# Hybrid layer: sparse attention, pooling and state-space branches with gated merge

A Trainium2 kernel in Tile, and a series of changes to it. Each change is traced through the code, then its result is given.

`x_prep` RMS-normalises 512 prompt rows and 32 sample rows, transposes them on the Tensor engine against `ident`, and `hsplit` stores each value as a high and a low float32r part in `s.hhi` and `s.hlo`. Each `Unit` takes a slice of a weight matrix loaded by DMA, splits it the same way, and accumulates three products (high·high, low·high, high·low) into a "z" PSUM tile. A consumer then evacuates that tile into "u" or "e" tiles and may append a generator to `s.sides`, and these side generators build the attention, pooling, convolution and state-space branches between the dense units. Tiles of a tag share a fixed number of slots, and Tile derives all semaphores from the reads and writes in the order in which the code traces them.

## The inputs

The reference program's inputs, by name, type and shape:

~~~text
x_prompt: float32 [1, 512, 2048]
x_sample: float32 [8, 4, 2048]
cache_kv: float32 [1, 160, 128, 4, 2, 128]
cache_win: float32 [1, 8, 512, 2, 2, 128]
state_pool: float32 [1, 8, 15, 1024]
state_conv: float32 [1, 8, 3, 1536]
state_ssm: float32 [1, 8, 16, 64, 128]
page_table: int32 [8, 16]
norm_w: float32 [1, 2048]
w_in: float32 [1, 2048, 14376]
qk_gain: float32 [1, 4, 128]
cmp_pe: float32 [1, 2, 32, 128]
cmp_w: float32 [1, 2, 4096, 128]
pool_w: float32 [1, 4, 256, 256]
pool_scale: float32 [1, 1024]
conv_w: float32 [1, 4, 1536]
conv_b: float32 [1, 1536]
dt_bias: float32 [1, 16]
a_log: float32 [1, 16]
d_skip: float32 [1, 16]
mnorm_w: float32 [1, 1024]
w_branch: float32 [1, 3, 1024, 2048]
w_out: float32 [1, 2048, 2048]
~~~

## The kernel

This version passes the check below. Parts that the changes do not touch are left out, as marked.

~~~python
from contextlib import ExitStack
import numpy as np
import concourse.bass as bass
import concourse.tile as tile
from concourse import mybir
F = mybir.dt.float32
R = mybir.dt.float32r
BF = mybir.dt.bfloat16
I32 = mybir.dt.int32
U32 = mybir.dt.uint32
AF = mybir.ActivationFunctionType
OP = mybir.AluOpType
AX = mybir.AxisListType
PSUM = bass.MemoryType.PSUM
NEG = -1.0e30
T = 544
NP = 512
H = 272
DM = 2048
NIN = 14376
C_Q, C_KV, C_NG, C_NZ, C_PU, C_PZ, C_MZ, C_XB, C_DT, C_MG = (
    0, 1024, 2560, 2584, 3608, 4632, 5656, 6680, 8216, 8232)
SC = 128.0 ** -0.5
EPS = 1e-6
USZ = 608
MGA = 24
RATE_SSD = 1.7
RATE_MG = 1.5
BRY = 4
AHEAD = 2
NU = 32
def _blocks():
# ... lines 33 to 68 left out
    pos = np.concatenate([np.arange(512, dtype=f), np.tile(2048 + np.arange(4, dtype=f), 8)])
# ... lines 70 to 99 left out
    d["iota"] = np.tile(np.arange(34, dtype=f), (128, 1))
# ... lines 101 to 108 left out
_A, _D, _U = _blocks()
OFF_A, CST_A = _pack(_A)
OFF_D, CST_D = _pack(_D)
OFF_U, CST_U = _pack(_U)
class Prog:
# ... lines 114 to 118 left out
    def pool(s, name, **kw):
        es = ExitStack()
        s.ctx.push(es)
        return es, es.enter_context(s.tc.tile_pool(name=name, bufs=kw.pop("bufs", 1), **kw))
    def nm(s, p):
        s.n += 1
        return f"{p}{s.n}"
    def U(s, p="u", shape=None):
        return s.up.tile([128, USZ], F, name=s.nm(p), tag="u", bufs=s.NU)
    def A(s, p="a"):
        return s.ps.tile([128, 512], F, name=s.nm(p), tag="a", bufs=4)
    def Z(s, p="z"):
        return s.ps.tile([128, 2, 512], F, name=s.nm(p), tag="z", bufs=2)
    def small(s, w, p="sm"):
        return s.sm.tile([128, 24], F, name=s.nm(p), tag="sm", bufs=24)[:, :w]
    def mm(s, out, l, r, start=True, stop=True, **kw):
        return s.nc.tensor.matmul(out, l, r, start=start, stop=stop, **kw)
    def tr(s, out, in_, k=128):
        return s.nc.tensor.transpose(out, in_, s.c("ident")[:k, :k])
    def c(s, name):
        if name in OFF_A:
            o, w = OFF_A[name]
            return s.cst[:, o:o + w]
        o, w = OFF_D[name]
        return s.cstd[:, o:o + w]
    def cu(s, *names):
        u = s.U("cu")
        o, e = OFF_U[names[0]][0], sum(OFF_U[names[-1]])
        s.nc.sync.dma_start(u[:, :e - o], s.a["cst_u"][:, o:e])
        return [u[:, OFF_U[n][0] - o:sum(OFF_U[n]) - o] for n in names]
    def act(s, out, in_, f=AF.Copy, **kw):
        return s.nc.scalar.activation(out, in_, f, **kw)
    def tt(s, out, a, b, op=OP.mult, eng=None):
        return (eng or s.nc.vector).tensor_tensor(out, a, b, op=op)
    def ts(s, out, a, s1, op0=OP.mult, s2=None, op1=None, eng=None):
# ... lines 154 to 156 left out
        return e.tensor_scalar(out, a, s1, s2, op0=op0, op1=op1)
    def stt(s, out, a, sc, b, op0=OP.mult, op1=OP.mult):
        return s.nc.vector.scalar_tensor_tensor(out, a, sc, b, op0=op0, op1=op1)
    def rsqrt(s, out, ss, scale, tmp, eps=EPS):
        p = out.shape[0]
        s.ts(ss, ss, scale, OP.mult, eps, OP.add)
        s.act(out, ss, AF.Sqrt)
        s.nc.vector.reciprocal(out, out)
        s.tt(tmp, out, out)
        s.tt(tmp, tmp, ss)
        s.ts(tmp, tmp, -0.5, OP.mult, 1.5, OP.add)
        s.tt(out, out, tmp)
    def setup(s):
        nc, a = s.nc, s.a
        _, s.ps = s.pool("ps", space=PSUM)
        _, s.cp0 = s.pool("cst")
        s.cst = s.cp0.tile([128, CST_A.shape[1]], F, name="cst")
        s.sm = s.pool("sm")[1]
# ... lines 175 to 177 left out
        s.rate = 1.0
        dt = lambda n, sh: s.tc.dram_tile(sh, F, name=n)
        s.oT = dt("oT", [8, 128, T])
        s.nzd = dt("nzd", [8, 128, T])
        s.mzd = dt("mzd", [8, 128, T])
        s.brd = dt("brd", [24, 128, T])
        s.mgd = dt("mgd", [48, 128, T])
        s.acd = dt("acd", [16, T])
        s.ckd = [dt(f"ckd{b}", [16, 128, 512]) for b in range(8)]
    def tables(s):
        nc, a = s.nc, s.a
        nc.sync.dma_start(s.cst[:, 128:], a["cst_a"][:, 128:])
        pe = s.U("pe")[:64, :128]
        nc.sync.dma_start(pe, a["cmp_pe"].rearrange("o c l d -> (o c l) d"))
        yield from s.params()
        p = s.A()
        s.tr(p[:, :64], pe, 64)
        s.pe = s.cp0.tile([128, 64], F, name="peT")
        nc.vector.tensor_copy(s.pe, p[:, :64])
        s.late_consts()
        yield
    def params(s):
        nc, a = s.nc, s.a
        prm = s.U("prm")[:, :128]
        r = 0
        for nme, rows in (("norm_w", 16), ("qk_gain", 4), ("pool_scale", 8), ("conv_w", 48),
                          ("conv_b", 12), ("mnorm_w", 8)):
            src = a[nme]
            nc.sync.dma_start(prm[r:r + rows, :], bass.AP(tensor=src.tensor, offset=src.offset,
                                                          ap=[[128, rows], [1, 128]]))
            r += rows
        trineg, sneg = s.cu("trineg", "sneg")
        yield
        p = s.A()
        s.tr(p[:, :96], prm[:96, :], 96)
        s.prm = s.cp0.tile([128, 96], F, name="prmT")
        nc.vector.tensor_copy(s.prm, p[:, :96])
        s.nw = s.prm[:, 0:16]
        s.gain = s.prm[:, 16:20]
        s.cwh = s.cp0.tile([128, 60], F, name="cwh")
        s.ts(s.cwh, s.prm[:, 28:88], 0.5)
        s.mnh = s.cp0.tile([128, 8], F, name="mnh")
        s.ts(s.mnh, s.prm[:, 88:96], 0.5)
        s.psh = s.cp0.tile([128, 8], F, name="psh")
        s.ts(s.psh, s.prm[:, 20:28], 0.5)
        s.zb = s.cp0.tile([128, 256], BF, name="zb")
        nc.gpsimd.memset(s.zb, 0.0)
        s.trib = s.cp0.tile([128, 128], BF, name="trib")
        nc.vector.tensor_copy(s.trib, trineg)
        s.snegb = s.cp0.tile([32, 32], BF, name="snegb")
        nc.vector.tensor_copy(s.snegb, sneg[:32])
        s.identb = s.cp0.tile([128, 128], BF, name="identb")
        nc.vector.tensor_copy(s.identb, s.c("ident"))
        s.identr = s.cp0.tile([128, 128], R, name="identr")
        nc.vector.tensor_copy(s.identr, s.c("ident"))
        yield
    def x_prep(s):
        nc, a = s.nc, s.a
        X, J, W = {}, {}, []
        nw = a["norm_w"]
        row = lambda q, n: bass.AP(tensor=nw.tensor, offset=nw.offset + 512 * q, ap=[[0, n], [1, 512]])
        xs = s.U("xs")
        src = a["x_sample"].rearrange("b j d -> (b j) d")
        for q in range(4):
            nc.sync.dma_start(xs[32 * q:32 * q + 32, :512], src[:, q * 512:q * 512 + 512])
        nc.sync.dma_start(s.cst[:, :128], a["cst_a"][:, :128])
        for i in range(4):
            X[i] = [s.U("x") for _ in range(4)]
            for q in range(4):
                nc.sync.dma_start(X[i][q][:, :512], a["x_prompt"][0, i * 128:i * 128 + 128, q * 512:q * 512 + 512])
            if i == 0:
                w4 = s.U("nw4")
                for q in range(4):
                    nc.sync.dma_start(w4[32 * q:32 * q + 32, :512], row(q, 32))
                mod, = s.cu("mod32")
                for q in range(4):
                    W.append(s.U("nw"))
                    nc.sync.dma_start(W[q][:, :512], row(q, 128))
        yield
        dummy = s.small(1)
        nc.vector.memset(dummy, 1.0)
        s.act(dummy, dummy, AF.Sqrt)
        def square(x, o):
            j = s.U("junk")
            s.act(j[:, :512], x[:, :512], AF.Square, accum_out=o)
        ss = s.small(8)
        square(xs, ss[:, 0:1])
        p = s.A("xss")
        s.mm(p[:, :1], mod, ss[:, 0:1])
        nc.vector.tensor_copy(ss[:, 1:2], p[:, :1])
        s.rsqrt(ss[:, 2:3], ss[:, 1:2], 1.0 / DM, ss[:, 3:4])
        s.stt(xs[:, :512], xs[:, :512], ss[:, 2:3], w4[:, :512])
        p = s.A("xT")
        pv = p.rearrange("p (q e c) -> p e q c", q=4, e=4)
        for e in range(4):
            s.tr(pv[:, e], xs[:, e * 128:e * 128 + 128])
        s.hsplit(p.rearrange("p (k c) -> p k c", k=16), s.hhi[:, :, NP:T], s.hlo[:, :, NP:T])
        def norms(i):
            ss = J[i] = s.small(8)
            for q in range(4):
                square(X[i][q], ss[:, q:q + 1])
        def scale(i):
            ss = J.pop(i)
            nc.vector.tensor_reduce(ss[:, 4:5], ss[:, :4], axis=AX.X, op=OP.add)
            s.rsqrt(ss[:, 5:6], ss[:, 4:5], 1.0 / DM, ss[:, 6:7])
            for q in range(4):
                s.stt(X[i][q][:, :512], X[i][q][:, :512], ss[:, 5:6], W[q][:, :512])
        def turn(i):
            xs = X.pop(i)
            c = slice(i * 128, i * 128 + 128)
            for q in range(4):
                p = s.A("xT")
                for e in range(4):
                    s.tr(p[:, e * 128:e * 128 + 128], xs[q][:, e * 128:e * 128 + 128])
                k = slice(4 * q, 4 * q + 4)
                s.hsplit(p.rearrange("p (e c) -> p e c", e=4), s.hhi[:, k, c], s.hlo[:, k, c])
        for i in range(5):
            if i < 4:
                norms(i)
            if i:
                turn(i - 1)
            if i < 4:
                scale(i)
            yield
    def ids(s, b, i, n):
        t = s.U("pt").bitcast(I32)[0:1]
        s.nc.sync.dma_start(t[:, :n], s.a["page_table"][b:b + 1, i:i + n])
        return t
    def page(s, t, i):
        src = s.a["cache_kv"]
        v = s.nc.sync.value_load(t[0:1, i:i + 1], min_val=0, max_val=src.shape[1] - 1)
        return src[0, bass.ds(v, 1)].rearrange("n t k g d -> (n t) (k g d)")
    def stage_pages(s):
        for b in range(8):
            t = s.ids(b, 0, 16)
            for i in range(16):
                s.nc.sync.dma_start(s.ckd[b][i], s.page(t, i)[:, :512])
                yield
    def rows(s, raw, q, bl, kind, lq):
        nc = s.nc
        b = 2 * q + bl
        if kind > 1:
            t = s.ids(b, 4 * lq, 4)
        for e in range(4):
            if e % 2 == 0:
                u = s.U("kr")
                if kind < 2:
                    src = s.ckd[b].rearrange("i (c l) x -> (i c) l x", l=16)
                    nc.sync.dma_start(u[:, :512].rearrange("p (l x) -> p l x", l=2),
                                      src[:, 4 * lq + e:4 * lq + e + 2, 256 * kind:256 * kind + 256])
            o = 256 * (e % 2)
            if kind > 1:
                nc.sync.dma_start(u[:, o:o + 256], s.page(t, e)[:, 256 * kind:256 * kind + 256])
            raw[bl, e] = (u, o)
    def pace(s, r):
        s.rate = r
    def step(s, n=1):
        for _ in range(n):
            s.sides = [g for g in s.sides if next(g, s) is not s]
    def drive(s, gen):
        for _ in gen:
            s.step()
    def fill(s, units, ld=6, lp=3):
        for i in range(-ld, 0):
            units[i + ld].dma()
            if i + lp >= 0:
                yield
                units[i + lp].prep()
# ... lines 346 to 359 left out
    def dense(s, name, nk, M, mov, load, consumer, pads=None):
        us = [Unit(s, name, nk, M, mov, load, consumer, q, pads) for q in range(nk // 4)]
        for u in us[1:]:
            u.st = us[0].st
        return us
    def w_in_load(s, parts):
        src = s.a["w_in"]
        def load(raw, k0):
            for d0, col, n in parts:
                s.nc.sync.dma_start(raw[:, :, d0:d0 + n], bass.AP(
                    tensor=src.tensor, offset=src.offset + k0 * 128 * NIN + col,
                    ap=[[NIN, 128], [128 * NIN, 8], [1, n]]))
        return load
    def hsplit(s, src, hi, lo):
        s.act(hi, src)
        s.tt(lo, src, hi.bitcast(F), OP.subtract)
    def open_d(s):
        nc = s.nc
        s.d_cm, s.dp = s.pool("dph")
        s.hhi = s.dp.tile([128, 16, T], R, name="hhi")
        s.hlo = s.dp.tile([128, 16, T], R, name="hlo")
        s.cstd = s.dp.tile([128, CST_D.shape[1]], F, name="cstd")
        s.peb = s.dp.tile([128, 256], F, name="peb")
    def late_consts(s):
        (s.cs,), (s.sn,) = s.cu("cos"), s.cu("sin")
        s.nc.sync.dma_start(s.cstd, s.a["cst_d"])
    def hmov(s, k):
        return s.hhi[:, k], s.hlo[:, k]
    def z2(s, ps, M=128):
        return ps[:M, :, :H]
    def u2(s, u, M=128):
        return u[:M, :T].rearrange("p (h c) -> p h c", h=2)
    def ss_acc(s, sq, n, acc, first):
# ... lines 393 to 401 left out
        yield
    def norm_rope(s, raws, acc, gains, todo):
        rs, tmp = s.U("rs"), s.U("rt")
        s.rsqrt(rs[:8, :T], acc[:8, :T], 1.0 / 128, tmp[:8, :T])
# ... lines 406 to 424 left out
    def stage_kv(s):
        nc = s.nc
        s.kv = {}
        s.qT = {}
        s.kv_done = False
        s.ksT = s.dp.tile([128, 2, 2, 32], F, name="ksT")
        s.vsT = s.dp.tile([128, 2, 2, 32], F, name="vsT")
        s.qs = s.dp.tile([128, 4, 4, 32], F, name="qs")
        nc.gpsimd.memset(s.qs, 0.0)
        kacc, qacc = {}, {}
        units = []
        def ev(u, ps):
            s.act(s.u2(u), s.z2(ps))
        def kv_con(t):
            kind, kv, g = t // 4, (t // 2) % 2, t % 2
            def con(ps):
                u = s.kv[t] = s.U("kv")
                ev(u, ps)
                if kv == 0:
                    n = kind * 2 + g
                    if n == 0:
                        kacc[0] = s.U("kacc")
                    sq = s.U("sq")
                    s.act(s.u2(sq), s.z2(ps), AF.Square)
                    s.sides.append(s.ss_acc(sq, n, kacc[0], n == 0))
                elif kind:
                    s.nc.gpsimd.tensor_copy(s.vsT[:, kind - 1, g], u[:, NP:T])
                if t == 11:
                    s.sides.append(s.kv_side(kacc))
            return con
        def q_con(h):
            g = h // 4
            def con(ps):
                u = s.qT[h] = s.U("q")
                ev(u, ps)
                if h % 4 == 0:
                    qacc[g] = s.U("qacc")
                sq = s.U("sq")
                s.act(s.u2(sq), s.z2(ps), AF.Square)
                s.sides.append(s.ss_acc(sq, h % 4, qacc[g], h % 4 == 0))
                if h % 4 == 3:
                    s.sides.append(s.chain(s.q_side(g, qacc), s.attn_p(g), *([s.samp()] if g else [])))
            return con
        for t in range(12):
            units += s.dense("kv", 16, 128, s.hmov, s.w_in_load([(0, C_KV + 128 * t, 128)]), kv_con(t))
        units += s.dense("gd", 16, 48, s.hmov, s.w_in_load([(0, C_NG, 24), (32, C_DT, 16)]), s.gd_con,
                         pads=(24, 32))
        for h in range(8):
            units += s.dense("q", 16, 128, s.hmov, s.w_in_load([(0, C_Q + 128 * h, 128)]), q_con(h))
        return units
    def chain(s, *gens):
        for g in gens:
            yield from g
# ... lines 478 to 484 left out
    def gate_side(s):
        nc = s.nc
        s.gn = s.dp.tile([128, 4, 24], F, name="gn")
        s.gns = s.dp.tile([128, 4, 3], F, name="gns")
# ... lines 489 to 508 left out
    def kv_side(s, kacc):
# ... lines 510 to 512 left out
        yield
        def todo(n):
            kind, g = n // 2, n % 2
            if kind:
# ... lines 517 to 544 left out
        s.kcp = s.dp.tile([128, 64], F, name="kcp")
        s.vc4 = s.dp.tile([128, 2, 128], F, name="vc4")
        ws = {}
        def wl(n):
            if n < 16:
                c, j = divmod(n, 8)
# ... lines 551 to 602 left out
    def q_side(s, g, qacc):
        raws = [(e, s.qT[g * 4 + e]) for e in range(4)]
        yield
        def todo(e):
            for bl in range(2):
                s.nc.gpsimd.tensor_copy(
# ... lines 609 to 611 left out
    def attn_p(s, g):
# ... lines 613 to 625 left out
        E = s.U("cE")
# ... lines 627 to 651 left out
        for e in range(4):
            h = g * 4 + e
            O = s.A("O")
# ... lines 655 to 657 left out
            PP, PT = {}, {}
            def sa(n):
                br, i = us[n]
                L = i * 128 + 128
                S = s.A("S")
# ... lines 663 to 667 left out
                P = s.U("P")
# ... lines 669 to 674 left out
            def sb(n):
                br, i = us[n]
                P = PP.pop(n)
                L = i * 128 + 128
# ... lines 679 to 684 left out
                else:
                    nc.vector.tensor_copy(PT[n][:, :L], t[:, :L])
            def sc(n):
                br, i = us[n]
                pt = PT.pop(n)
# ... lines 690 to 708 left out
    def silu2(s, ps):
        th = s.U("th")
        s.act(s.u2(th), s.z2(ps), AF.Tanh, scale=0.5)
        s.stt(s.u2(th), s.u2(th), 1.0, s.z2(ps), OP.add, OP.mult)
        return th
    def z_units(s, col, dst, name):
        units = []
        for t in range(8):
            def con(ps, t=t):
                th = s.silu2(ps)
                s.nc.sync.dma_start(dst[t], th[:, :T])
            units += s.dense(name, 16, 128, s.hmov, s.w_in_load([(0, col + 128 * t, 128)]), con)
        return units
    def pool_units(s):
        nc, a = s.nc, s.a
        units = []
        sp = a["state_pool"][0].rearrange("b r c -> (b r) c")
        s.spn = {}
        pl, sz, pw = {}, {}, {}
        def u_side(t, u):
            gi = t // 2
            w = 2 << gi
            nc.sync.dma_start(a["o_pool_s"][0, t, 0:11, :], a["state_pool"][0, t, 4:15, :])
            if t % 4 == 0:
                s.spn[0] = s.U("spn")
                nc.sync.dma_start(s.spn[0][:120, :512], sp[:, t * 128:t * 128 + 512])
            yield
            p = s.A("spT")
            s.tr(p[:, :120], s.spn[0][:120, (t % 4) * 128:(t % 4) * 128 + 128], 120)
            s.tr(p[:15, 128:256], u[:, 497:512])
            s.tr(p[:32, 256:384], u[:, NP:T])
            se = s.dp.tile([128, 8, 19], F, name=s.nm("se"), tag="se", bufs=3)
            nc.vector.tensor_copy(se[:, :, :15], p[:, :120].rearrange("p (b r) -> p b r", b=8))
            nc.gpsimd.tensor_copy(se[:, :, 15:], u[:, NP:T].rearrange("p (b j) -> p b j", b=8))
            no = s.dp.tile([32, 256], F, name=s.nm("no"), tag="no", bufs=3)
            s.act(no[:15, :128], p[:15, 128:256])
            s.act(no[:, 128:], p[:32, 256:384])
            nc.sync.dma_start(a["o_pool_p"][0, 0, :, t * 128:t * 128 + 128], no[:15, :128])
            nc.sync.dma_start(a["o_pool_s"][0, :, 11:15, t * 128:t * 128 + 128], no[:, 128:])
            yield
            sp_, ss_ = u, se
            for e in range(gi + 1):
                sh = 1 << e
                n = s.U("ps")
                s.tt(n[:, sh:NP], sp_[:, sh:NP], sp_[:, :NP - sh], OP.add)
                nc.gpsimd.tensor_copy(n[:, :sh], sp_[:, :sh])
                lo = 2 * sh - 1
                m = s.dp.tile([128, 8, 19], F, name=s.nm("se"), tag="se2", bufs=3)
                s.tt(m[:, :, lo:], ss_[:, :, lo:], ss_[:, :, lo - sh:19 - sh], OP.add, eng=nc.gpsimd)
                sp_, ss_ = n, m
                yield
            x = s.U("pl")
            s.stt(x[:, 16:NP], sp_[:, 16:NP], 1.0 / w, u[:, 16:NP], OP.mult, OP.subtract)
            s.tt(x[:, :16], sp_[:, :16], s.c("invc")[:, gi * 16:gi * 16 + 16])
            s.tt(x[:, :16], x[:, :16], u[:, :16], OP.subtract)
            s.stt(x[:, NP:T].rearrange("p (b j) -> p b j", b=8), ss_[:, :, 15:], 1.0 / w,
                  u[:, NP:T].rearrange("p (b j) -> p b j", b=8), OP.mult, OP.subtract)
            hi, lo = s.U("plh"), s.U("pll")
            s.hsplit(x[:, :T], hi.bitcast(R)[:, :T], lo.bitcast(R)[:, :T])
            pl[t] = (hi.bitcast(R), lo.bitcast(R))
            if t % 2:
                wr, wh, wl = s.U("pw"), s.U("pwh"), s.U("pwl")
                nc.sync.dma_start(wr[:, :512].rearrange("p (k d) -> p k d", k=2),
                                  a["pool_w"][0, gi].rearrange("(k p) d -> p k d", p=128))
                s.hsplit(wr[:, :512], wh.bitcast(R)[:, :512], wl.bitcast(R)[:, :512])
                pw[gi] = (wh.bitcast(R), wl.bitcast(R))
            yield
        def z_side(t):
            gi, m = t // 2, t % 2
            yield
            while gi not in pw:
                yield
            wh, wl = pw[gi]
            o = sz.pop(t)
            for hf in range(2):
                c = slice(hf * H, hf * H + H)
                p = s.A("pm")
                n = 0
                for k in range(2):
                    xh, xl = pl[gi * 2 + k]
                    wc = slice(k * 256 + m * 128, k * 256 + m * 128 + 128)
                    for w_, x_ in ((wh, xh), (wl, xh), (wh, xl)):
                        s.mm(p[:, :H], w_[:, wc], x_[:, c], n == 0, n == 5)
                        n += 1
# ... lines 793 to 800 left out
            def con(ps):
                u = s.U("pu")
                s.act(s.u2(u), s.z2(ps))
                s.sides.append(u_side(t, u))
            return con
        def z_con(t):
            def con(ps):
                sz[t] = s.silu2(ps)
                s.sides.append(z_side(t))
            return con
        for gi in range(4):
            for t in (2 * gi, 2 * gi + 1):
                units += s.dense("pu", 16, 128, s.hmov, s.w_in_load([(0, C_PU + 128 * t, 128)]), u_con(t))
            for t in (2 * gi, 2 * gi + 1):
                units += s.dense("pz", 16, 128, s.hmov, s.w_in_load([(0, C_PZ + 128 * t, 128)]), z_con(t))
        return units
    def xbc_units(s):
        nc, a = s.nc, s.a
        units = []
        sc = a["state_conv"][0].rearrange("b r c -> (b r) c")
        ocs = a["o_conv_s"][0].rearrange("b r c -> (b r) c")
        s.xb = {}
        nat = {}
        def side(t, u):
            i, e = t // 4, t % 4
            cs = slice(i * 512, i * 512 + 512)
            if e == 0:
                nat["in"], nat["out"] = s.U("scn"), s.U("nco")
                nc.sync.dma_start(nat["in"][:24, :512], sc[:, cs])
            cc = s.dp.tile([128, 27], F, name=s.nm("cc"), tag="cc", bufs=3)
            ext = s.dp.tile([128, 8, 7], F, name=s.nm("ext"), tag="ext", bufs=3)
            us = u[:, NP:T].rearrange("p (b j) -> p b j", b=8)
            nc.gpsimd.tensor_copy(cc[:, :3], u[:, 509:512])
            nc.gpsimd.tensor_copy(cc[:, 3:].rearrange("p (b j) -> p b j", b=8), us[:, :, 1:])
            nc.gpsimd.tensor_copy(ext[:, :, 3:], us)
            acc = s.U("xb")
            w = lambda j: s.cwh[:, j * 12 + t:j * 12 + t + 1]
            s.ts(acc[:, :NP], u[:, :NP], w(3), OP.mult, s.cwh[:, 48 + t:49 + t], OP.add)
            yield
            p = s.A("scT")
            s.tr(p[:, :24], nat["in"][:24, e * 128:e * 128 + 128], 24)
            s.tr(p[:27, 128:256], cc)
            nc.vector.tensor_copy(ext[:, :, :3], p[:, :24].rearrange("p (b r) -> p b r", b=8))
            s.act(nat["out"][:27, e * 128:e * 128 + 128], p[:27, 128:256])
            if e == 3:
                nc.sync.dma_start(a["o_conv_p"][0, 0, :, cs], nat["out"][:3, :512])
                nc.sync.dma_start(ocs[:, cs], nat["out"][3:27, :512])
            for j in range(3):
                h = 3 - j
                s.stt(acc[:, h:NP], u[:, :NP - h], w(j), acc[:, h:NP], OP.mult, OP.add)
            yield
            av = acc[:, NP:T].rearrange("p (b j) -> p b j", b=8)
            s.ts(av, ext[:, :, 3:], w(3), OP.mult, s.cwh[:, 48 + t:49 + t], OP.add)
            for j in range(3):
                s.stt(av, ext[:, :, j:j + 4], w(j), av, OP.mult, OP.add)
            th = s.U("xth")
            s.act(th[:, :T], acc[:, :T], AF.Tanh)
            s.stt(acc[:, :T], th[:, :T], 1.0, acc[:, :T], OP.add, OP.mult)
            s.xb[t] = acc
            if t == 11:
                s.sides.append(s.ssd())
            yield
        for t in range(12):
            def con(ps, t=t):
                u = s.U("xr")
                s.act(s.u2(u), s.z2(ps))
                s.sides.append(side(t, u))
            units += s.dense("xbc", 16, 128, s.hmov, s.w_in_load([(0, C_XB + 128 * t, 128)]), con)
        return units
    def dt_side(s):
# ... lines 871 to 873 left out
        s.dsk = s.dp.tile([128, 8], F, name="dsk")
# ... lines 875 to 908 left out
        s.dn = s.dp.tile([128, 5, 32], F, name="dn")
# ... lines 910 to 925 left out
        s.acs = s.dp.tile([128, 5, 16], F, name="acs")
        s.eac = s.dp.tile([128, 5, 16], F, name="eac")
        s.dte = s.dp.tile([128, 5, 16], F, name="dte")
        s.dce = s.dp.tile([128, 4, 16], F, name="dce")
        s.dcs = s.dp.tile([128, 8, 8], F, name="dcs")
        s.eaq = s.dp.tile([128, 4], F, name="eaq")
# ... lines 932 to 947 left out
    def h64(s, v, n=8):
        return v.rearrange("p (h d) -> p h d", h=n)
    def hb(s, v, n=8):
        return v[:, :, None].to_broadcast([v.shape[0], n, 64])
    def ssd(s):
        nc, a = s.nc, s.a
        yield
        BT, CT = [s.xb[8], s.xb[9]], [s.xb[10], s.xb[11]]
        St = [s.U("St") for _ in range(2)]
        one = lambda h, n: s.c("ident")[:16, h:h + 1].to_broadcast([16, n])
        for c in range(4):
# ... lines 959 to 985 left out
            ES = {}
            def ld(k):
                E = ES[k] = s.U("E")
                nc.sync.dma_start(E[:, :NP].rearrange("p (e l) -> p e l", e=4),
                                  s.acd[4 * k:4 * k + 4, cs][None].to_broadcast([128, 4, 128]))
            def dec(k):
                E = ES[k]
# ... lines 993 to 999 left out
            def out(k):
                E = ES.pop(k)
# ... lines 1002 to 1047 left out
    def ssd_sample(s, BT, CT, one):
# ... lines 1049 to 1085 left out
        for b in range(8):
            load(b + 2)
            bm = s.dp.tile([32, 256], F, name=s.nm("bm"), tag="bm", bufs=2)
# ... lines 1089 to 1123 left out
        E = s.U("E")
# ... lines 1125 to 1145 left out
    def m_norm(s):
# ... lines 1147 to 1149 left out
        for g in range(2):
            P = [s.A("ms") for _ in range(2)]
# ... lines 1152 to 1165 left out
            for e in range(4):
                t = g * 4 + e
                y = s.xb.pop(t)
                s.stt(y[:, :T], y[:, :T], s.mnh[:, t:t + 1], rs[:, :T])
                nc.sync.dma_start(s.brd[16 + t], y[:, :T])
            yield
    def samp(s):
        nc, a = s.nc, s.a
        oc = s.dp.tile([128, 4, 128], F, name="oc")
        imp = s.dp.tile([128, 34], F, name="imp")
        cnt = s.dp.tile([128, 34], F, name="cnt")
        os_ = s.U("os")
        CI = [(ci, ci // 2, ci % 2) for ci in range(4)]
        todo = []
        for x in range(2):
            todo += [(2 * x + y, 0, lq) for y in range(2) for lq in range(4)]
            todo += [(2 * x + y, 1, lq) for lq in range(4) for y in range(2)]
        todo += [(q, kind, lq) for q in range(4) for kind in (2, 3) for lq in range(4)]
        ready = []
        def need(n=1):
            while todo and len(ready) < AHEAD + n:
                q, kind, lq = todo.pop(0)
                raw = {}
                for bl in range(2):
                    s.rows(raw, q, bl, kind, lq)
                ready.append(raw)
            return ready.pop(0) if n else None
        s.ocT = os_[:, 256:512].rearrange("p (x c) -> p x c", x=2)
        for x in range(2):
            yield from s.samp_cmp(x, imp, CI, need)
        for j0, j1 in ((0, 17), (17, 33)):
            n = j1 - j0
            x, y, z = (s.U("rk")[:, :n * 33].rearrange("p (j i) -> p j i", i=33) for _ in range(3))
            bi = lambda v: v[:, None, :33].to_broadcast([128, n, 33])
            bj = lambda v: v[:, j0:j1, None].to_broadcast([128, n, 33])
            s.tt(x, bi(imp), bj(imp), OP.is_gt)
            s.tt(y, bi(imp), bj(imp), OP.is_equal)
# ... lines 1203 to 1208 left out
        for q in range(4):
            yield from s.samp_group(q, oc, cnt, os_, CI, need)
        with nc.allow_non_contiguous_dma(reason="sample columns"):
            nc.sync.dma_start(s.oT.rearrange("h p t -> p h t")[:, :, NP:T],
                              os_[:, :256].rearrange("p (h t) -> p h t", h=8))
        yield
    def cmp_w(s, c, j):
# ... lines 1216 to 1218 left out
        return w
    def keys4(s, raw, CI, out):
        for ci, bl, g in CI:
            p = s.A("kT")
# ... lines 1223 to 1233 left out
    def samp_cmp(s, x, imp, CI, need):
# ... lines 1235 to 1238 left out
        QW = [s.U("QW") for _ in range(8)]
        W = {j: s.cmp_w(0, j) for j in (0, 4)}
# ... lines 1241 to 1273 left out
        for y in range(2):
            q = 2 * x + y
            S = s.A("cS")
# ... lines 1277 to 1329 left out
        UT = []
        W = {}
# ... lines 1332 to 1364 left out
        for j in range(8):
            w = W.pop(j)
            if j + 2 < 8:
                W[j + 2] = s.cmp_w(1, j + 2)
            for e in range(4):
                l = 4 * (j % 4) + e
                v = UT[l // 2][:, (l % 2) * 256:(l % 2) * 256 + 256].rearrange("p (b h w) -> p h b w", b=8, h=2)[:, j // 4]
                s.mm(p[:, :128].rearrange("p (b w) -> p b w", b=8), w[:, e * 128:e * 128 + 128], v, j == 0 and e == 0, False,
                     skip_group_check=True)
            yield
        for y in range(2):
            v = pgt[:, y].rearrange("p (c h w) -> p h c w", c=4, h=2)[:, 0]
            s.mm(p[:, 64 * y:64 * y + 64].rearrange("p (b w) -> p b w", b=4), s.peb[:, 128:], v, False, y == 1,
                 skip_group_check=True)
        nc.vector.tensor_copy(s.ocT[:, x], p[:, :128])
        yield
    def samp_group(s, q, oc, cnt, os_, CI, need):
        nc, a = s.nc, s.a
        bq = s.dp.tile([128, 33], F, name=s.nm("bq"), tag="bq", bufs=2)
        nk = s.dp.tile([128, 2, 16], F, name=s.nm("nk"), tag="nk", bufs=2)
        wn = {}
        for bl in range(2):
            b = 2 * q + bl
            src = a["cache_win"][0, b].rearrange("t k g d -> t (k g d)")
            dst = a["o_win_s"][0, b].rearrange("t k g d -> t (k g d)")
            for e in range(4):
                u = s.U("wn")
                nc.sync.dma_start(u[:, :NP], src[e * 128:e * 128 + 128])
                lo = 4 if e == 0 else 0
                nc.sync.dma_start(dst[e * 128 + lo - 4:e * 128 + 124], u[lo:, :NP])
                wn[bl, e] = (u, 0)
        p = s.A("bq")
        ql = s.qs[:, q].rearrange("p c w -> p (c w)")
        for br in range(2):
            s.mm(p[:, 64 + 16 * br:80 + 16 * br], ql, s.ksT[:, br, :, 8 * q:8 * q + 8])
        s.tt(nk, p[:, 64:96].rearrange("p (k x) -> p k x", k=2),
             s.c("nkneg")[:, None, :].to_broadcast([128, 2, 16]), OP.add)
        yield
        vn = s.U("vn")
        vx = s.dp.tile([128, 2, 16], F, name=s.nm("vx"), tag="vx", bufs=2)
        for br in range(2):
            nc.gpsimd.tensor_copy(vx[:, br].rearrange("p (g x) -> p g x", g=2), s.vsT[:, br, :, 8 * q:8 * q + 8])
        p = s.A("vn")
        for br in range(2):
            s.tr(p[:16, br * 128:br * 128 + 128], vx[:, br])
        s.act(vn[:16, :256], p[:16, :256])
        yield
        def keyT(raw, got):
            out = []
            yield from s.keys4(raw, CI, out)
            p = s.A("sS")
            for ci, bl, g in CI:
                s.mm(p[32 * ci:32 * ci + 32], s.qs[:, q, ci], out[ci][:, :NP])
            got.append(p)
        def soft(S, br, mx, n):
            sm = s.small(8)
            nc.vector.tensor_reduce(mx[:, n - 1:n], nk[:, br], axis=AX.X, op=OP.max)
            nc.vector.tensor_reduce(mx[:, 7:8], mx[:, :n], axis=AX.X, op=OP.max)
            s.ts(mx[:, 7:8], mx[:, 7:8], -1e29, OP.max, -SC, OP.mult)
            for i, u in enumerate(S):
                s.act(u[:, :NP], u[:, :NP], AF.Exp, bias=mx[:, 7:8], scale=SC, accum_out=sm[:, i:i + 1])
            s.act(nk[:, br], nk[:, br], AF.Exp, bias=mx[:, 7:8], scale=SC, accum_out=sm[:, n - 1:n])
            yield
            nc.vector.tensor_reduce(sm[:, 7:8], sm[:, :n], axis=AX.X, op=OP.add)
            s.ts(sm[:, 7:8], sm[:, 7:8], 1e-30, OP.max)
            nc.vector.reciprocal(sm[:, 7:8], sm[:, 7:8])
            s.tt(sm[:, 7:8], sm[:, 7:8], s.gns[:, q, 1 + br:2 + br])
            yield sm[:, 7:8]
        def values(S, br, raws, scale):
            po = s.A("sO")
            s.mm(po[:, :128], s.zb[:, :128], s.zb[:, :128], True, False, skip_group_check=True)
            p = s.A("nT")
            s.tr(p[:16, :128], nk[:, br])
            nt = s.U("nT")
            s.act(nt[:16, :128], p[:16, :128])
            for n, u in enumerate(S):
                raw = raws(n)
                p = s.A("sP")
                for e in range(4):
                    s.tr(p[:, e * 128:e * 128 + 128], u[:, e * 128:e * 128 + 128])
                pt = s.U("sP")
                if n % 2:
                    s.act(pt[:, :NP], p)
                else:
                    nc.vector.tensor_copy(pt[:, :NP], p)
                yield
                if n == 0:
                    s.mm(po[:, :128], nt[:16, :128], vn[:16, br * 128:br * 128 + 128], False, False,
                         skip_group_check=True)
                for e in range(4):
                    for ci, bl, g in CI:
                        v, c = raw[bl, e]
                        s.mm(po[32 * ci:32 * ci + 32, :128], pt[:, e * 128 + 32 * ci:e * 128 + 32 * ci + 32],
                             v[:, c + g * 128:c + g * 128 + 128], False, n == len(S) - 1 and e == 3,
                             skip_group_check=True)
                yield
            if br:
                s.ts(oc[:, q], po[:, :128], scale)
            else:
                s.stt(oc[:, q], po[:, :128], scale, oc[:, q], OP.mult, OP.add)
# ... lines 1465 to 1471 left out
        for sc in soft([sw], 1, mx, 2):
            yield
        yield from values([sw], 1, lambda n: {k_: (u, 256) for k_, (u, _) in wn.items()}, sc)
        p = s.A("bq")
        r = slice(32 * q, 32 * q + 16)
        s.mm(p[:, :33], s.c("rep")[r], cnt[r, :33])
        nc.vector.tensor_copy(bq, p[:, :33])
        s.ts(nk[:, 0], nk[:, 0], bq[:, 32:33], OP.add)
        mx = s.small(8)
        S = []
        for lq in range(4):
            got = []
            yield from keyT(need(), got)
            u = s.U("sS")
            s.tt(u[:, :NP].rearrange("p (k c) -> p k c", k=8), got[0].rearrange("p (k c) -> p k c", k=8),
                 bq[:, 8 * lq:8 * lq + 8, None].to_broadcast([128, 8, 64]), OP.add)
            nc.vector.tensor_reduce(mx[:, lq:lq + 1], u[:, :NP], axis=AX.X, op=OP.max)
            S.append(u)
            yield
        for sc in soft(S, 0, mx, 5):
            yield
        yield from values(S, 0, lambda n: need(), sc)
        p = s.A("soT")
        s.tr(p[:, :128], oc[:, q])
        for bl in range(2):
            s.tt(os_[:, :256].rearrange("p (g r t) -> p g t r", g=2, r=4)[:, :, (2 * q + bl) * 4:(2 * q + bl) * 4 + 4],
                 p[:, bl * 64:bl * 64 + 64].rearrange("p (g w) -> p g w", g=2)[:, :, :16].rearrange(
                     "p g (j r) -> p g j r", r=4),
                 s.ocT[:, q // 2].rearrange("p (y b g j r) -> p y b g j r", y=2, b=2, g=2, j=4)[:, q % 2, bl], OP.add)
        yield
    def mg_units(s, t0, t1):
        units = []
        for t in range(t0, t1):
            def con(ps, t=t):
                th = s.U("mg")
                s.act(s.u2(th), s.z2(ps), AF.Tanh, scale=0.5)
                s.nc.sync.dma_start(s.mgd[t], th[:, :T])
            units += s.dense("mg", 16, 128, s.hmov, s.w_in_load([(0, C_MG + 128 * t, 128)]), con)
        return units
    def E(s, p="e"):
        return s.ep.tile([128, T], F, name=s.nm(p), tag="e", bufs=s.NE)
    def br_tile(s, t, new):
        nc = s.nc
        x = s.U("bx")
        sc = 1.0
        if t < 8:
            z = s.U("bz")
            nc.sync.dma_start(x[:, :T], s.oT[t])
            nc.sync.dma_start(z[:, :T], s.nzd[t])
            s.tt(x[:, :T], x[:, :T], z[:, :T])
            sc = 0.5
        else:
            nc.sync.dma_start(x[:, :T], s.brd[t])
        s.split(x, new, sc, s.bh, s.bl, t)
    def br_early(s):
        s.bh, s.bl = {}, {}
# ... lines 1528 to 1531 left out
    def open_e(s):
# ... lines 1533 to 1537 left out
        for t in list(range(20, 24)) + list(range(8, 16)):
            s.br_tile(t, s.E)
    def split(s, x, new, sc, dh, dl, t):
        hi, lo = new("bh"), new("bl")
        hi, lo = hi.bitcast(R), lo.bitcast(R)
# ... lines 1543 to 1545 left out
    def branch_units(s):
# ... lines 1547 to 1549 left out
        def load(b, d):
            def f(raw, k0):
                s.nc.sync.dma_start(raw, src[0, b, k0 * 128:k0 * 128 + 1024, d * 128:d * 128 + 128].rearrange(
                    "(k p) c -> p k c", p=128))
# ... lines 1554 to 1559 left out
                def con(ps, b=b, d=d):
                    th = gt.pop((b, d))
                    if b == 0:
                        m = s.mrg[d] = s.E("mr")
                        s.stt(s.u2(m), s.u2(th), 1.0, s.z2(ps), OP.add, OP.mult)
                    else:
                        m = s.mrg[d]
                        s.stt(s.u2(th), s.u2(th), 1.0, s.z2(ps), OP.add, OP.mult)
                        s.tt(m, m, th[:, :T], OP.add)
# ... lines 1569 to 1576 left out
    def out_units(s):
# ... lines 1578 to 1582 left out
        def load(d):
            def f(raw, k0):
                nc.sync.dma_start(raw, src[0, k0 * 128:k0 * 128 + 1024, d * 128:d * 128 + 128].rearrange(
                    "(k p) c -> p k c", p=128))
# ... lines 1587 to 1609 left out
        for d in range(16):
            def con(ps, d=d):
                y = s.E("y")
                s.act(s.u2(y), s.z2(ps))
                s.sides.append(fin(d, y))
            units += s.dense("wo", 16, 128, lambda k: (s.mh[k], s.ml[k]), load(d), con)
        return units
    def run(s):
        s.setup()
        s.open_d()
        xp = s.x_prep()
        next(xp)
        units = s.stage_kv()
        f = s.fill(units)
        next(f)
        for _ in range(4):
            next(xp)
        for _ in f:
            pass
        for _ in xp:
            pass
        s.sides.append(s.tables())
        s.sides.append(s.stage_pages())
        units += s.z_units(C_NZ, s.nzd, "nz")
        units += s.z_units(C_MZ, s.mzd, "mz")
        units.append(Mark(lambda: s.pace(RATE_MG)))
        units += s.mg_units(0, MGA)
        units.append(Mark(lambda: s.pace(1.0)))
        units += s.pool_units()
        units += s.xbc_units()
        units.append(Mark(lambda: s.pace(RATE_SSD)))
        units += s.mg_units(MGA, 48)
        units.append(Mark(s.open_e))
        units += s.branch_units()
        units.append(Mark(lambda: s.pace(1.0)))
        units.append(Mark(s.open_f))
        units += s.out_units()
        s.run_units(units)
# ... lines 1648 to 1651 left out
    def __init__(s, f):
        s.mm = f
    def dma(s):
        pass
    prep = dma
class Unit:
# ... lines 1658 to 1661 left out
    def dma(s):
        P = s.P
# ... lines 1664 to 1667 left out
        raw = P.w.tile([128, 8, 128], F, name=P.nm("wr"), tag="wr", bufs=4)
# ... lines 1669 to 1672 left out
    def prep(s):
        P = s.P
        raw = s.st.pop(("raw", s.q))
        r = raw[:, (s.q % 2) * 4:(s.q % 2) * 4 + 4, :s.M]
        hi = P.w.tile([128, 4, 128], R, name=P.nm("wh"), tag="wh", bufs=4)
        lo = P.w.tile([128, 4, 128], R, name=P.nm("wl"), tag="wl", bufs=4)
        P.hsplit(r, hi[:, :, :s.M], lo[:, :, :s.M])
        s.w = (hi, lo)
    def mm(s):
        P, M = s.P, s.M
        if s.q == 0:
            s.st["ps"] = P.Z("zin")
        ps = s.st["ps"]
        wh, wl = s.w
        for k in range(4):
            kk = s.q * 4 + k
            xh, xl = s.mov(kk)
            for m, (w_, x_) in enumerate(((wh, xh), (wl, xh), (wh, xl))):
                for hf in range(2):
                    P.mm(ps[:M, hf, :H], w_[:, k, :M], x_[:, hf * H:hf * H + H],
                         kk == 0 and m == 0, kk == s.nk - 1 and m == 2)
        if s.q == s.nk // 4 - 1:
            s.consumer(s.st.pop("ps"))
def hybrid_layer_kernel(tc, args):
    with ExitStack() as ctx:
        Prog(ctx, tc, args).run()
_INS = [
# ... lines 1700 to 1703 left out
_OUTS = [
# ... lines 1705 to 1717 left out
def kernel(**inputs):
# ... lines 1719 to 1724 left out
    for name, v in data.items():
        arrays[f"in_{name}_dram"] = v
        args[name] = nc.dram_tensor(f"in_{name}_dram", v.shape, mybir.dt.from_np(v.dtype), kind="ExternalInput").ap()
    for i, (name, shape) in enumerate(_OUTS):
        args[name] = nc.dram_tensor(f"out_{i}_dram", shape, F, kind="ExternalOutput").ap()
# ... lines 1730 to 1734 left out
~~~

## The check

Each version is built for the chip and then run in the instruction-level simulator with its race detector on. The run must end, and the outputs must be finite and agree with the reference within bounds. A version can fail by a data race (a PSUM bank conflict among them), a semaphore race, a deadlock, NaN or inf, wrong values, a read of memory that it has not written, or a refusal by the build. The simulator fills memory that was never written with NaN and refuses most reads of bytes that still belong to an earlier tile. Tile gives a tile its slot at its first write; tiles of one tag take their slots in the order in which the code first writes them, while other ready work may be reordered; a deadlock over slots is found when the kernel is built.

## Change 1, to the kernel above

~~~diff
--- before.py
+++ after.py
@@ -240,16 +240,16 @@
         src = a["x_sample"].rearrange("b j d -> (b j) d")
         for q in range(4):
             nc.sync.dma_start(xs[32 * q:32 * q + 32, :512], src[:, q * 512:q * 512 + 512])
-        nc.sync.dma_start(s.cst[:, :128], a["cst_a"][:, :128])
+        mod, = s.cu("mod32")
+        w4 = s.U("nw4")
         for i in range(4):
             X[i] = [s.U("x") for _ in range(4)]
             for q in range(4):
                 nc.sync.dma_start(X[i][q][:, :512], a["x_prompt"][0, i * 128:i * 128 + 128, q * 512:q * 512 + 512])
             if i == 0:
-                w4 = s.U("nw4")
                 for q in range(4):
                     nc.sync.dma_start(w4[32 * q:32 * q + 32, :512], row(q, 32))
-                mod, = s.cu("mod32")
+                nc.sync.dma_start(s.cst[:, :128], a["cst_a"][:, :128])
                 for q in range(4):
                     W.append(s.U("nw"))
                     nc.sync.dma_start(W[q][:, :512], row(q, 128))
@@ -260,18 +260,6 @@
         def square(x, o):
             j = s.U("junk")
             s.act(j[:, :512], x[:, :512], AF.Square, accum_out=o)
-        ss = s.small(8)
-        square(xs, ss[:, 0:1])
-        p = s.A("xss")
-        s.mm(p[:, :1], mod, ss[:, 0:1])
-        nc.vector.tensor_copy(ss[:, 1:2], p[:, :1])
-        s.rsqrt(ss[:, 2:3], ss[:, 1:2], 1.0 / DM, ss[:, 3:4])
-        s.stt(xs[:, :512], xs[:, :512], ss[:, 2:3], w4[:, :512])
-        p = s.A("xT")
-        pv = p.rearrange("p (q e c) -> p e q c", q=4, e=4)
-        for e in range(4):
-            s.tr(pv[:, e], xs[:, e * 128:e * 128 + 128])
-        s.hsplit(p.rearrange("p (k c) -> p k c", k=16), s.hhi[:, :, NP:T], s.hlo[:, :, NP:T])
         def norms(i):
             ss = J[i] = s.small(8)
             for q in range(4):
@@ -291,9 +279,24 @@
                     s.tr(p[:, e * 128:e * 128 + 128], xs[q][:, e * 128:e * 128 + 128])
                 k = slice(4 * q, 4 * q + 4)
                 s.hsplit(p.rearrange("p (e c) -> p e c", e=4), s.hhi[:, k, c], s.hlo[:, k, c])
+        ss = s.small(8)
+        square(xs, ss[:, 0:1])
+        def sample():
+            p = s.A("xss")
+            s.mm(p[:, :1], mod, ss[:, 0:1])
+            nc.vector.tensor_copy(ss[:, 1:2], p[:, :1])
+            s.rsqrt(ss[:, 2:3], ss[:, 1:2], 1.0 / DM, ss[:, 3:4])
+            s.stt(xs[:, :512], xs[:, :512], ss[:, 2:3], w4[:, :512])
+            p = s.A("xT")
+            pv = p.rearrange("p (q e c) -> p e q c", q=4, e=4)
+            for e in range(4):
+                s.tr(pv[:, e], xs[:, e * 128:e * 128 + 128])
+            s.hsplit(p.rearrange("p (k c) -> p k c", k=16), s.hhi[:, :, NP:T], s.hlo[:, :, NP:T])
         for i in range(5):
             if i < 4:
                 norms(i)
+            if i == 0:
+                sample()
             if i:
                 turn(i - 1)
             if i < 4:
@@ -1622,11 +1625,9 @@
         units = s.stage_kv()
         f = s.fill(units)
         next(f)
-        for _ in range(4):
-            next(xp)
+        for _ in xp:
+            pass
         for _ in f:
-            pass
-        for _ in xp:
             pass
         s.sides.append(s.tables())
         s.sides.append(s.stage_pages())
~~~

The change moves the `mod32` load ahead of the prompt tiles and the `ident` load behind `X[0]`, wraps the sample normalisation in `sample()` called after `norms(0)`, and drains `xp` before `f`. Two things are to be checked: whether the "u" tiles, `w4` included, obtain slots in their first-write order without a deadlock, and whether `s.cst[:, :128]` is written before every transpose reading it.

Up to the first `yield`, "u" tiles are first written in this order: `xs`, the tile behind `mod`, four of `X[0]`, `w4`, four of `W`, then twelve of `X[1]` to `X[3]`. That is 23 tiles against `NU = 32`. The early call `w4 = s.U("nw4")` takes no slot; the slot comes with the `row(q, 32)` loads, behind `X[0]`. The 17 `junk` tiles that follow have one access each, their own Square activation, so each returns its slot without needing a later "u" tile. Nine free slots and self-releasing tiles leave no circle.

The DMA into `s.cst[:, :128]` stands inside `if i == 0`, before that `yield`. The first transposes are in `sample()`, called at `i == 0` of the later loop, and `turn(0)` follows at `i == 1`. Each `s.tr` is therefore traced after the DMA and waits for it as a read after a write.

`sample()` takes `mod`, `w4` and `ss[:, 0:1]`, all written by then. Draining `xp` runs through `turn(3)`, and `s.run_units(units)` comes afterwards, so the matmuls find `s.hhi` and `s.hlo` filled.

Verdict: it passes the check.

Result: the version passed the check.

## Change 2, to the kernel above

~~~diff
--- before.py
+++ after.py
@@ -240,7 +240,8 @@
         src = a["x_sample"].rearrange("b j d -> (b j) d")
         for q in range(4):
             nc.sync.dma_start(xs[32 * q:32 * q + 32, :512], src[:, q * 512:q * 512 + 512])
-        nc.sync.dma_start(s.cst[:, :128], a["cst_a"][:, :128])
+        mod, = s.cu("mod32")
+        w4 = s.U("nw4")
         for i in range(4):
             X[i] = [s.U("x") for _ in range(4)]
             for q in range(4):
~~~

The change puts an `s.cu("mod32")` load and an `s.U("nw4")` call in `x_prep` where the DMA into `s.cst[:, :128]` stood, and keeps the later `mod` and `w4` lines. Two things are to be checked: whether `mod` and `w4` name loaded tiles when the sample rows use them, and whether the `ident` columns of `s.cst` are written before `s.tr` reads them.

`s.cu("mod32")` is now called twice, and each call takes a new tile and starts its own DMA. `s.mm(p[:, :1], mod, ss[:, 0:1])` uses the second binding, made inside `if i == 0`. The first `s.U("nw4")` tile is rebound before any write, so it takes no slot; the second receives four loads of 32 rows, which cover all 128 partitions. Both names hold loaded tiles, and the spare `mod` tile makes 24 "u" tiles against `NU = 32`.

`s.tr` reads `s.c("ident")[:k, :k]`, which is 128 columns at `k=128`. In the kernel above, `x_prep` transposes before `s.tables()` is appended, so `ident` has to lie in the part that `x_prep` loaded, `s.cst[:, :128]`. The diff removes exactly that DMA. The load left in `tables` starts at column 128 and is traced after `xp` is finished.

The four transposes of `xs` are the first readers, and they take `s.cst` bytes that hold no written data. The read is refused there. On a chip it would likely be harmful too: the Trainium skill's TensorE page describes a transpose as a matmul against identity, and leftover bytes are no identity.

Verdict: it reads memory that it has not written, or goes out of bounds.

Result: the version read memory that it had not written, or went out of bounds.

~~~text
RuntimeError: Attempt to read data for sbuf tensor cst_61 (id: 6) accessed memory that's uninitialized
~~~

## Change 3, on top of change 1

~~~diff
--- before.py
+++ after.py
@@ -223,13 +223,13 @@
         s.zb = s.cp0.tile([128, 256], BF, name="zb")
         nc.gpsimd.memset(s.zb, 0.0)
         s.trib = s.cp0.tile([128, 128], BF, name="trib")
-        nc.vector.tensor_copy(s.trib, trineg)
+        nc.gpsimd.tensor_copy(s.trib, trineg)
         s.snegb = s.cp0.tile([32, 32], BF, name="snegb")
-        nc.vector.tensor_copy(s.snegb, sneg[:32])
+        nc.gpsimd.tensor_copy(s.snegb, sneg[:32])
         s.identb = s.cp0.tile([128, 128], BF, name="identb")
-        nc.vector.tensor_copy(s.identb, s.c("ident"))
+        nc.gpsimd.tensor_copy(s.identb, s.c("ident"))
         s.identr = s.cp0.tile([128, 128], R, name="identr")
-        nc.vector.tensor_copy(s.identr, s.c("ident"))
+        nc.gpsimd.tensor_copy(s.identr, s.c("ident"))
         yield
     def x_prep(s):
         nc, a = s.nc, s.a
@@ -1625,9 +1625,11 @@
         units = s.stage_kv()
         f = s.fill(units)
         next(f)
+        for _ in range(4):
+            next(xp)
+        for _ in f:
+            pass
         for _ in xp:
-            pass
-        for _ in f:
             pass
         s.sides.append(s.tables())
         s.sides.append(s.stage_pages())
~~~

The change moves four constant copies in `params` from the Vector engine to GpSimd, and makes `run` advance `xp` four times, drain `f`, then finish `xp`. Two things are to be checked: whether every GpSimd copy has only SBUF operands and gives the converted values its readers expect, and whether the last `turn` writes `s.hhi` and `s.hlo` before any matmul reads those columns.

`trineg` and `sneg` are views of the "u" tile that `s.cu` loads, and `s.c("ident")` is a view of `s.cst`. The destinations `s.trib`, `s.snegb`, `s.identb` and `s.identr` come from `s.cp0`, a pool opened without `space=PSUM`. The Trainium skill's PSUM page says GpSimd cannot reach PSUM; all eight operands are in SBUF, and the copy of `p[:, :96]` out of PSUM stays on `nc.vector`. The destination dtypes are still `BF` and `R`, so each copy converts to the type its readers were built for, and the 0 and 1 of `ident` are exact in both. Tile makes the readers wait for GpSimd.

The first `next(xp)` stops behind the loads. Four more run `i` = 0 to 3, which includes `sample()` and `turn(2)`. The printed loop of `fill` calls `dma()` and `prep()`, and `prep` splits `raw` weights. Finishing `xp` then runs `turn(3)`, which writes columns 384 to 511.

The matmuls read `s.hhi` and `s.hlo` through `hmov` in `Unit.mm`, driven by `s.run_units(units)`, traced after that last write. They wait for it.

Verdict: it passes the check.

Result: the version passed the check.

## Change 4, to the kernel above

This one passes the check and is taken as given; a later change starts from it.

~~~diff
--- before.py
+++ after.py
@@ -299,9 +299,9 @@
             if i < 4:
                 scale(i)
             yield
-    def ids(s, b, i, n):
+    def ids(s, b, nb, i, n):
         t = s.U("pt").bitcast(I32)[0:1]
-        s.nc.sync.dma_start(t[:, :n], s.a["page_table"][b:b + 1, i:i + n])
+        s.nc.sync.dma_start(t[:, :nb * n].rearrange("o (b i) -> o b i", b=nb), s.a["page_table"][None, b:b + nb, i:i + n])
         return t
     def page(s, t, i):
         src = s.a["cache_kv"]
@@ -309,15 +309,13 @@
         return src[0, bass.ds(v, 1)].rearrange("n t k g d -> (n t) (k g d)")
     def stage_pages(s):
         for b in range(8):
-            t = s.ids(b, 0, 16)
+            t = s.ids(b, 1, 0, 16)
             for i in range(16):
                 s.nc.sync.dma_start(s.ckd[b][i], s.page(t, i)[:, :512])
                 yield
-    def rows(s, raw, q, bl, kind, lq):
+    def rows(s, raw, q, bl, kind, lq, t):
         nc = s.nc
         b = 2 * q + bl
-        if kind > 1:
-            t = s.ids(b, 4 * lq, 4)
         for e in range(4):
             if e % 2 == 0:
                 u = s.U("kr")
@@ -327,7 +325,7 @@
                                       src[:, 4 * lq + e:4 * lq + e + 2, 256 * kind:256 * kind + 256])
             o = 256 * (e % 2)
             if kind > 1:
-                nc.sync.dma_start(u[:, o:o + 256], s.page(t, e)[:, 256 * kind:256 * kind + 256])
+                nc.sync.dma_start(u[:, o:o + 256], s.page(t, 4 * bl + e)[:, 256 * kind:256 * kind + 256])
             raw[bl, e] = (u, o)
     def pace(s, r):
         s.rate = r
@@ -724,7 +722,11 @@
         units = []
         sp = a["state_pool"][0].rearrange("b r c -> (b r) c")
         s.spn = {}
-        pl, sz, pw = {}, {}, {}
+        pl, sz, pw, pwr = {}, {}, {}, {}
+        def spn_load(i):
+            s.spn[i] = s.U("spn")
+            nc.sync.dma_start(s.spn[i][:120, :512], sp[:, i * 512:i * 512 + 512])
+        units.append(Mark(lambda: spn_load(0)))
         def u_side(t, u):
             gi = t // 2
             w = 2 << gi
@@ -820,13 +822,18 @@
         sc = a["state_conv"][0].rearrange("b r c -> (b r) c")
         ocs = a["o_conv_s"][0].rearrange("b r c -> (b r) c")
         s.xb = {}
-        nat = {}
+        nat, nxt = {}, []
+        def scn_load(i):
+            nxt.append(s.U("scn"))
+            nc.sync.dma_start(nxt[-1][:24, :512], sc[:, i * 512:i * 512 + 512])
+        units.append(Mark(lambda: scn_load(0)))
         def side(t, u):
             i, e = t // 4, t % 4
             cs = slice(i * 512, i * 512 + 512)
             if e == 0:
-                nat["in"], nat["out"] = s.U("scn"), s.U("nco")
-                nc.sync.dma_start(nat["in"][:24, :512], sc[:, cs])
+                nat["in"], nat["out"] = nxt.pop(0), s.U("nco")
+                if i < 2:
+                    scn_load(i + 1)
             cc = s.dp.tile([128, 27], F, name=s.nm("cc"), tag="cc", bufs=3)
             ext = s.dp.tile([128, 8, 7], F, name=s.nm("ext"), tag="ext", bufs=3)
             us = u[:, NP:T].rearrange("p (b j) -> p b j", b=8)
@@ -1181,18 +1188,23 @@
             todo += [(2 * x + y, 0, lq) for y in range(2) for lq in range(4)]
             todo += [(2 * x + y, 1, lq) for lq in range(4) for y in range(2)]
         todo += [(q, kind, lq) for q in range(4) for kind in (2, 3) for lq in range(4)]
-        ready = []
+        ready, pts = [], []
         def need(n=1):
             while todo and len(ready) < AHEAD + n:
                 q, kind, lq = todo.pop(0)
                 raw = {}
+                t = pts.pop(0) if kind > 1 else None
+                if todo and todo[0][1] > 1:
+                    pts.append(s.ids(2 * todo[0][0], 2, 4 * todo[0][2], 4))
                 for bl in range(2):
-                    s.rows(raw, q, bl, kind, lq)
+                    s.rows(raw, q, bl, kind, lq, t)
                 ready.append(raw)
             return ready.pop(0) if n else None
         s.ocT = os_[:, 256:512].rearrange("p (x c) -> p x c", x=2)
         for x in range(2):
             yield from s.samp_cmp(x, imp, CI, need)
+        s.wn = {}
+        s.window(0)
         for j0, j1 in ((0, 17), (17, 33)):
             n = j1 - j0
             x, y, z = (s.U("rk")[:, :n * 33].rearrange("p (j i) -> p j i", i=33) for _ in range(3))
@@ -1378,21 +1390,24 @@
                  skip_group_check=True)
         nc.vector.tensor_copy(s.ocT[:, x], p[:, :128])
         yield
+    def window(s, q):
+        wn = s.wn[q] = {}
+        for bl in range(2):
+            src = s.a["cache_win"][0, 2 * q + bl].rearrange("t k g d -> t (k g d)")
+            for e in range(4):
+                u = s.U("wn")
+                s.nc.sync.dma_start(u[:, :NP], src[e * 128:e * 128 + 128])
+                wn[bl, e] = (u, 0)
     def samp_group(s, q, oc, cnt, os_, CI, need):
         nc, a = s.nc, s.a
         bq = s.dp.tile([128, 33], F, name=s.nm("bq"), tag="bq", bufs=2)
         nk = s.dp.tile([128, 2, 16], F, name=s.nm("nk"), tag="nk", bufs=2)
-        wn = {}
+        wn = s.wn.pop(q)
         for bl in range(2):
-            b = 2 * q + bl
-            src = a["cache_win"][0, b].rearrange("t k g d -> t (k g d)")
-            dst = a["o_win_s"][0, b].rearrange("t k g d -> t (k g d)")
+            dst = a["o_win_s"][0, 2 * q + bl].rearrange("t k g d -> t (k g d)")
             for e in range(4):
-                u = s.U("wn")
-                nc.sync.dma_start(u[:, :NP], src[e * 128:e * 128 + 128])
                 lo = 4 if e == 0 else 0
-                nc.sync.dma_start(dst[e * 128 + lo - 4:e * 128 + 124], u[lo:, :NP])
-                wn[bl, e] = (u, 0)
+                nc.sync.dma_start(dst[e * 128 + lo - 4:e * 128 + 124], wn[bl, e][0][lo:, :NP])
         p = s.A("bq")
         ql = s.qs[:, q].rearrange("p c w -> p (c w)")
         for br in range(2):
@@ -1490,7 +1505,11 @@
             yield
         for sc in soft(S, 0, mx, 5):
             yield
-        yield from values(S, 0, lambda n: need(), sc)
+        def raws(n):
+            if n == 2 and q < 3:
+                s.window(q + 1)
+            return need()
+        yield from values(S, 0, raws, sc)
         p = s.A("soT")
         s.tr(p[:, :128], oc[:, q])
         for bl in range(2):
@@ -1505,7 +1524,7 @@
             def con(ps, t=t):
                 th = s.U("mg")
                 s.act(s.u2(th), s.z2(ps), AF.Tanh, scale=0.5)
-                s.nc.sync.dma_start(s.mgd[t], th[:, :T])
+                s.nc.scalar.dma_start(s.mgd[t], th[:, :T])
             units += s.dense("mg", 16, 128, s.hmov, s.w_in_load([(0, C_MG + 128 * t, 128)]), con)
         return units
     def E(s, p="e"):
~~~

## Change 5, on top of change 4

~~~diff
--- before.py
+++ after.py
@@ -301,15 +301,16 @@
             yield
     def ids(s, b, nb, i, n):
         t = s.U("pt").bitcast(I32)[0:1]
-        s.nc.sync.dma_start(t[:, :nb * n].rearrange("o (b i) -> o b i", b=nb), s.a["page_table"][None, b:b + nb, i:i + n])
+        s.nc.sync.dma_start(t[:, :nb * n].rearrange("p (b n) -> p b n", b=nb), s.a["page_table"][None, b:b + nb, i:i + n])
         return t
     def page(s, t, i):
         src = s.a["cache_kv"]
         v = s.nc.sync.value_load(t[0:1, i:i + 1], min_val=0, max_val=src.shape[1] - 1)
         return src[0, bass.ds(v, 1)].rearrange("n t k g d -> (n t) (k g d)")
     def stage_pages(s):
+        nx = s.ids(0, 1, 0, 16)
         for b in range(8):
-            t = s.ids(b, 1, 0, 16)
+            t, nx = nx, s.ids(b + 1, 1, 0, 16) if b < 7 else None
             for i in range(16):
                 s.nc.sync.dma_start(s.ckd[b][i], s.page(t, i)[:, :512])
                 yield
@@ -1193,7 +1194,7 @@
             while todo and len(ready) < AHEAD + n:
                 q, kind, lq = todo.pop(0)
                 raw = {}
-                t = pts.pop(0) if kind > 1 else None
+                t = pts.pop(0) if pts else None
                 if todo and todo[0][1] > 1:
                     pts.append(s.ids(2 * todo[0][0], 2, 4 * todo[0][2], 4))
                 for bl in range(2):
~~~

The change makes `stage_pages` load the next batch's page ids before using the current ones, renames axes in the `ids` rearrange, and pops `pts` whenever it is non-empty. Two things are to be checked: whether the two `pt` tiles held by `stage_pages` fit the "u" slots and first-write order without a deadlock, and whether `pts.pop(0)` pairs each id tile with its own `(q, kind, lq)`.

`stage_pages` now holds two "pt" tiles: `t` with batch `b` and `nx` with batch `b + 1`, the last fetched at `b` = 6. The readers of each are 16 `value_load` calls, whose values feed DMAs from `cache_kv` into `s.ckd[b][i]`, a DRAM tile. Those steps need no slot of any tag, so once loaded a "pt" tile always gives its slot back. If "u" stood still, its 32 holders would all be other tiles, each needing a later "u" tile, and the version it starts from would stand still on the same holders. The extra tile closes no circle.

In `need`, an id tile is appended when `todo[0][1] > 1`, after the current entry has been taken off. The first append happens at the last kind 1 entry, where `pts` is still empty and `t` is `None`. Every kind 2 or 3 entry then pops one tile and, except for the last entry, appends the next, so `pts` never exceeds one and the popped tile belongs to that `(q, kind, lq)`.

The new pattern `"p (b n) -> p b n"` renames axes only: batch `bl` still starts at column `4 * bl`, where `rows` reads `4 * bl + e`.

Verdict: it passes the check.

Result: the version passed the check.

## Change 6, on top of change 3

~~~diff
--- before.py
+++ after.py
@@ -260,6 +260,18 @@
         def square(x, o):
             j = s.U("junk")
             s.act(j[:, :512], x[:, :512], AF.Square, accum_out=o)
+        ss = s.small(8)
+        square(xs, ss[:, 0:1])
+        p = s.A("xss")
+        s.mm(p[:, :1], mod, ss[:, 0:1])
+        nc.vector.tensor_copy(ss[:, 1:2], p[:, :1])
+        s.rsqrt(ss[:, 2:3], ss[:, 1:2], 1.0 / DM, ss[:, 3:4])
+        s.stt(xs[:, :512], xs[:, :512], ss[:, 2:3], w4[:, :512])
+        p = s.A("xT")
+        pv = p.rearrange("p (q e c) -> p e q c", q=4, e=4)
+        for e in range(4):
+            s.tr(pv[:, e], xs[:, e * 128:e * 128 + 128])
+        s.hsplit(p.rearrange("p (k c) -> p k c", k=16), s.hhi[:, :, NP:T], s.hlo[:, :, NP:T])
         def norms(i):
             ss = J[i] = s.small(8)
             for q in range(4):
@@ -1625,11 +1637,9 @@
         units = s.stage_kv()
         f = s.fill(units)
         next(f)
-        for _ in range(4):
-            next(xp)
+        for _ in xp:
+            pass
         for _ in f:
-            pass
-        for _ in xp:
             pass
         s.sides.append(s.tables())
         s.sides.append(s.stage_pages())
~~~

The change inserts the inline sample normalisation before `norms` while keeping the later `sample()` path, and makes `run` drain `xp` before `f`. Two things are to be checked: whether `s.hhi` and `s.hlo` columns `NP:T` hold their final values before the matmuls read them, and whether `xs` still holds the raw `x_sample` rows when the square and scale that determine those columns read it.

`run` drains `xp` completely before the rest of `f` and before `s.run_units(units)`, so every write to columns `NP:T` of `s.hhi` and `s.hlo` is traced ahead of the matmuls that read them. Those columns are now written twice: by the inserted inline code, and by `sample()` at `i == 0`, whose `hsplit` comes later and stays. The matmuls get a finished result, that of `sample()`.

The inserted code first squares the raw rows and runs `s.stt(xs[:, :512], xs[:, :512], ss[:, 2:3], w4[:, :512])`, which overwrites `xs` in place with x·r1·w. Below `turn`, the retained `ss = s.small(8)` and `square(xs, ss[:, 0:1])` then square those normalised rows. `sample()` derives r2 from that sum and multiplies by `w4` again, leaving x·r1·r2·w².

The scalar r2 is one factor per token, so it cannot undo the second `norm_w` factor, which differs from channel to channel. The 32 sample tokens enter every projection that reads `hmov` with squared weights, and the sample outputs come out wrong. The prompt columns come from `X[i]`, which `scale(i)` weights once, so they keep their values.

Verdict: it gives wrong values.

Result: the version gave wrong values.

~~~text
output 0 (1, 512, 2048): relative error 1.010e-06 (under 2e-2 is asked for); farthest at (0, 360, 1813): -2.655993700027466 for -2.655982494354248
output 1 (8, 4, 2048): relative error 3.693e-02 (under 2e-2 is asked for); farthest at (7, 3, 1881): -2.0005743503570557 for -1.7957886457443237
output 2 (1, 1, 512, 4, 2, 128): relative error 6.066e-07 (under 2e-2 is asked for); farthest at (0, 0, 488, 0, 1, 120): 2.0951833724975586 for 2.095177173614502
output 3 (1, 1, 512, 2, 2, 128): relative error 6.065e-07 (under 2e-2 is asked for); farthest at (0, 0, 78, 0, 0, 127): 2.3001205921173096 for 2.3001160621643066
output 4 (1, 1, 15, 1024): relative error 6.199e-07 (under 2e-2 is asked for); farthest at (0, 0, 14, 663): -2.58538556098938 for -2.5853898525238037
[cut]
~~~
